# A change to a kernel

A Trainium2 kernel in raw Bass. Each change is traced through the code before it is run; then its result is given, and at the end why.

## The inputs

From the reference program:

~~~python
D_MODEL = 1024
BATCH = 1
SEQ = 512
DEPTH = 4
N_MIXERS = 3
N_HYENA = (DEPTH + 2) // 3
N_ATTN = (DEPTH + 1) // 3
N_POOL = DEPTH // 3
EPS = 1e-6
HY_ORDER = 2
HY_SHORT = 3
HY_EMB = 33
HY_BANDS = (HY_EMB - 1) // 2
HY_FW = 64
HY_INNER = 2
HY_TARGET = 1e-2
HY_FAST_PCT = 0.3
HY_SLOW_PCT = 1.5
HY_MIN_DECAY = math.log(HY_TARGET) / HY_SLOW_PCT
HY_MAX_DECAY = math.log(HY_TARGET) / HY_FAST_PCT
HEAD_DIM = 64
N_HEADS = D_MODEL // HEAD_DIM
N_KV = N_HEADS // 4
GROUP = N_HEADS // N_KV
WINDOW = 128
BLOCK = 128
REL_BUCKETS = 32
REL_MAX_DIST = 128
POOL_WINDOWS = (2, 4, 8, 16)
POOL_GROUP = D_MODEL // len(POOL_WINDOWS)
D_FF = -(-8 * D_MODEL // (3 * 256)) * 256
DEPTH_2 = 1
GRID_W = 64
CTX_LEN = 256
N_MOD = 6
GDN_HEADS = 8
GDN_DK = 128
GDN_DV = 128
GDN_CONV = 5
GDN_CHUNK = 64
DT_MIN = 0.001
DT_MAX = 0.1
GDN_QKV_W = GDN_HEADS * (2 * GDN_DK + GDN_DV)
MLA_HEADS = 8
MLA_Q_LORA = 384
MLA_KV_LORA = 256
MLA_NOPE = 128
MLA_ROPE = 64
MLA_V = 128
Q_BLOCK = 128
def setup_inputs(seed=0):
    out = dict(first_inputs(seed))
    for name, value in second_inputs(seed + 1).items():
        if name != "x":
            out[name + "_2"] = value
    return out
def setup_inputs(seed=0):
    import zlib
    import numpy as np
    out = dict(_drawn_inputs(seed))
    spreads = {}
    factors = {'norm_mix': 3.016,
     'hy_b_in': 4.097,
     'hy_conv_b': 3.91,
     'hy_f_b1': 4.809,
     'hy_f_bi': 2.696,
     'hy_f_freq': 8.0,
     'at_q_gain': 8.0,
     'at_k_gain': 8.0,
     'at_sink': 8.0,
     'pl_b': 4.071,
     'pl_scale': 4.428,
     'ctx_2': 5.533,
     'b_mod_2': 7.116,
     'norm_attn_2': 8.0,
     'norm_mlp_2': 26.87,
     'gdn_out_norm_2': 26.031,
     'mla_q_a_norm_2': 23.404,
     'mla_kv_a_norm_2': 30.733,
     'w_uq_2': 3.117,
     'q_norm_2': 24.578,
     'k_norm_2': 26.15}
    for name, (base, spread) in spreads.items():
        noise = np.random.default_rng([zlib.crc32(name.encode()), seed]).standard_normal(out[name].shape)
        drawn = base * np.exp(spread * noise) if base else spread * noise
        out[name] = jnp.asarray(drawn.astype(out[name].dtype))
    for name, factor in factors.items():
        out[name] = (out[name] * factor).astype(out[name].dtype)
    return out
~~~

## The kernel

This version passes the check below. Parts that the changes do not touch are left out, as marked.

~~~python
from contextlib import ExitStack
import math
import numpy as np
import concourse.bass as bass
from concourse import mybir
F32 = mybir.dt.float32
F32R = mybir.dt.float32r
ALU = mybir.AluOpType
ACT = mybir.ActivationFunctionType
AX_X = mybir.AxisListType.X
P = 128
T = 512
TC = 256
D = 1024
DT = D // P
# ... lines 16 to 19 left out
RING = 4
LINE = 64
HEAD_GAP = 32
SLOT = 17 * P
BANKS = 4
NB = T // P
HEADS, KVH, HD = 16, 4, 64
# ... lines 27 to 31 left out
UNITS = 2 * CH
# ... lines 33 to 42 left out
    at, out = 0, {}
# ... lines 44 to 74 left out
SUB = 32
# ... lines 76 to 86 left out
FWD = [("cos", r, 1) for r in range(4)] + [("sin", r, 1) for r in range(4)] + [
    ("cos", 2, -1), ("cos", 3, -1), ("sin", 1, -1), ("sin", 2, -1)]
SIGNAL_PAIRS = ((("cos", 0), ("cos", 2)), (("sin", 0), ("sin", 2)), (("cos", 1), ("cos", 3)), (("sin", 1), ("sin", 3)))
FILTER_PAIRS = (
    (0, (("cos", 0, 1), ("cos", 2, 1)), (("cos", 1, 1), ("cos", 3, 1))),
# ... lines 92 to 97 stand in the diff
SINE_BLOCKS = (0, 3, 6)
MOD_AFTER, MOD_SUMS, MOD_OUT = 3, range(5, 9), 10
def first_block_blocks():
    out = []
    for layer in range(DEPTH):
        kind, s = layer % 3, layer // 3
# ... lines 104 to 111 left out
        half = []
# ... lines 113 to 129 left out
    at, out = 0, []
# ... lines 131 to 134 left out
def schedule_of(stages=99):
    out = []
    for layer in range(DEPTH):
        kind, s = layer % 3, layer // 3
# ... lines 139 to 147 left out
    at, out = 0, {}
    for name, arg in schedule:
# ... lines 150 to 188 left out
    acc, aux = {}, {}
# ... lines 190 to 221 left out
    for name, arg in schedule:
# ... lines 223 to 225 left out
def build_program(nc, stream, vecs, tabs, tabs2, x_in, ctx_in, first_mods, scratch, x_keep, diag, solved_t, solved_n, out, schedule):
# ... lines 227 to 229 left out
    with ExitStack() as stack:
        def sb(name, shape):
            return stack.enter_context(nc.sbuf_tensor(name, shape, F32))
        def sem(name):
            return stack.enter_context(nc.semaphore(name))
# ... lines 235 to 241 left out
        with nc.sbuf_tensor("xn_r", [P, DT, T], F32R) as xn_r:
            pass
        xn = sb("xn", [P, DT, T])
        with nc.sbuf_tensor("ring_r", [P, RING, SLOT], F32R) as ring_r:
            pass
        ring = sb("ring", [P, RING, SLOT])
        vec = lines("vec", NVEC)
        tab = lines("tab", NTAB)
        ones = lines("ones", P)
        ident = lines("ident", P)
# ... lines 252 to 256 left out
        with nc.sbuf_tensor("at_whi", [P, 2, 2 * DT * P], F32R) as at_whi:
            pass
        spectrum2 = sb("spectrum2", [P, 8, 512])
        with nc.sbuf_tensor("work", [P, WORK], F32) as work:
# ... lines 261 to 281 left out
        out_hi = [hyena_parts["out_hi"][:, 0], hyena_parts["out_hi"][:, 1], hyena_parts["hyena_hi"][:], halves_of[2][1]]
# ... lines 283 to 318 left out
        fwd = {name: TB("fwd")[:, P * j:P * (j + 1)] for j, name in enumerate(FWD)}
# ... lines 320 to 327 left out
        landed = [sem(f"landed{i}") for i in range(RING)]
        acc_full = sem("acc_full")
        acc_drained = [sem(f"acc_drained{b}") for b in range(BANKS)]
        aux_full = sem("aux_full")
        aux_drained = [sem(f"aux_drained{b}") for b in range(BANKS)]
# ... lines 333 to 340 left out
        conv_done = sem("conv_done")
        arg_set = sem("arg_set")
        sine_set = sem("sine_set")
# ... lines 344 to 352 stand in the diff
        hy_x_out = sem("hy_x_out")
        hy_x_back = sem("hy_x_back")
# ... lines 355 to 413 left out
        whi_set = sem("whi_set")
        wlo_set = sem("wlo_set")
        plain_set = sem("plain_set")
        xhi_set = sem("xhi_set")
        gate_tmp, h_tmp = xn[:, 0:2, :], xn[:, 2:4, :]
        hy, sines, filt, u_tm, U, tmpE, ctmp, zbias = carve(
# ... lines 420 to 427 stand in the diff
        redu = u_tm[:, 0:2, :]
        sine_in = u_tm[:, 2:4, :]
        pbuf = (zbias.rearrange("p a b -> p (a b)")[:, 0:T + 2], ctmp[:, 1].rearrange("p a b -> p (a b)")[:, 0:T + 2])
        K = (xn, spectrum2)
        brow = tmpE[0:HEADS, 0, :]
        (qk, v_tm, PT, o_at, bias, sq_qk, root_qk, L, top, inv_sum) = carve(
# ... lines 434 to 436 left out
        hc, o_gdn, gates = carve((DT, TC), (DT, T), (8, UNITS * GH))
# ... lines 438 to 471 left out
        at = 4 * MK
# ... lines 473 to 482 left out
        def bank(t, aux=False):
            return banks[t % BANKS + (BANKS if aux else 0)]
# ... lines 485 to 490 left out
        def _(sp):
# ... lines 492 to 508 left out
                    n["acc"] += tiles
# ... lines 510 to 512 left out
                    n["acc"] += tiles
# ... lines 514 to 531 left out
            def hyena(s):
# ... lines 533 to 558 left out
            def mod(_):
# ... lines 560 to 566 left out
            def gdn(_):
# ... lines 568 to 571 left out
                for t in range(LAST):
# ... lines 573 to 594 left out
                    for d in range(2):
                        rows = slice(32 * d, 32 * d + 24)
                        us = slice(CH * d, CH * (d + 1))
                        natural, turned = (solved_t, solved_n) if d == 0 else (solved_n, solved_t)
# ... lines 599 to 632 left out
        def _(pool):
# ... lines 634 to 641 left out
                    n["aux"] += tiles
# ... lines 643 to 695 left out
            def merge(_):
                first = starts[("merge", 0)]
                for j in range(16):
# ... lines 699 to 701 left out
                    nc.gpsimd.tensor_tensor(ring_r[:, w, 0:2 * DT * P], ring[:, w, 0:2 * DT * P], merge_whi[j % 2][:],
                                            ALU.subtract).then_inc(wlo_set, 1)
            def hyena(s):
                first = starts[("hyena", s)]
                def low_weights(k, high):
                    n["split"] += 1
                    pool.wait_ge(whi_set, n["split"])
                    w = ring[:, k % RING, 0:2 * DT * P]
                    nc.gpsimd.tensor_tensor(ring_r[:, k % RING, 0:2 * DT * P], w, high, ALU.subtract).then_inc(wlo_set, 1)
                for b in range(12):
                    low_weights(first + IN_BLOCK[b], in_hi[b])
                def decay(i):
                    k, at = ((first + 12, 22), (first + 14, 32), (first + 16, 40), (first + 17, 52))[i]
                    pool.wait_ge(landed[k % RING], 16 * (k // RING + 1))
                    factor = ring[:, k % RING, 0:2048].rearrange("p (a b) -> p a b", a=4)
                    for r in range(4):
                        t = n["acc"] + at + 2 * r
                        pool.wait_ge(acc_drained[t % BANKS], t // BANKS + 1)
                        pool.wait_ge(acc_drained[(t + 1) % BANKS], (t + 1) // BANKS + 1)
                        pair = filt[:, :, r, :]
                        nc.gpsimd.tensor_tensor(pair, pair, factor[:, r:r + 1, :].broadcast_to([P, 2, 512]),
                                                ALU.mult).then_inc(filt_set, 1)
# ... lines 724 to 735 stand in the diff
                n["hyena"] += 1
                n["aux"] += 3 + 4 * (1 + 8 + 4 + 8) + 4
                n["acc"] += 76
            def attention(s):
                first = starts[("attention", s)]
                for b in range(11):
                    n["split"] += 1
                    pool.wait_ge(whi_set, n["split"])
                    w = (first + b) % RING
                    nc.gpsimd.tensor_tensor(ring_r[:, w, 0:2 * DT * P], ring[:, w, 0:2 * DT * P], at_whi[:, b % 2, :],
                                            ALU.subtract).then_inc(wlo_set, 1)
# ... lines 747 to 754 left out
            run({"norm": count(2), "hyena": hyena,
                 "attention": attention, "pool": passes(0, 2 * DT), "ffn": split("ffn", FT + 2 * DT), "mod": nothing,
                 "modulate": lambda which: n.update(aux=n["aux"] + (2 if which else 3)), "decays": count(2),
                 "gdn": gdn, "mla": nothing, "merge": merge,
                 "mlp": split("mlp", 6 * DT)}, schedule)
# ... lines 760 to 766 stand in the diff
                k = blk.take()
                pe.wait_ge(landed[blk.place(k)], 16 * (blk.turn(k) + 1))
                return ring[:, blk.place(k), :].rearrange("p (w m) -> p w m", m=P)
            def open_acc():
                t = acc.take()
                if t >= BANKS:
                    pe.wait_ge(acc_drained[acc.place(t)], acc.turn(t))
                return bank(t)
            def open_aux():
                t = aux.take()
                if t >= BANKS:
                    pe.wait_ge(aux_drained[aux.place(t)], aux.turn(t))
                return bank(t, aux=True)
# ... lines 780 to 817 left out
            def split_pair(hi, lo, rhs, rhs_lo, ready, first, between=None):
                pair = [(open_acc(), at) for at in (0, DT)]
# ... lines 820 to 855 left out
            def hyena(s):
# ... lines 857 to 866 left out
                def block(high, x_high, x_low, ready):
                    k = blk.take()
                    n["split"] += 1
                    pe.wait_ge(wlo_set, n["split"])
# ... lines 871 to 877 left out
                def first_half(j):
                    k = blk.take()
                    n["split"] += 1
                    pe.wait_ge(wlo_set, n["split"])
# ... lines 882 to 884 left out
                    for at in (0, DT):
# ... lines 886 to 890 left out
                            mm(b[:], lo[:, at + m, :], z_hi[:, m, :], start=False, stop=False)
# ... lines 892 to 897 stand in the diff
                        mm(b[:], hi[:, at + m, :], z_lo[:, m, :], start=False, stop=False)
# ... lines 899 to 901 left out
                def turns(i):
                    o, c = i // 2, i % 2
                    for r in range(4):
                        b = open_aux()
                        for ct in range(4):
                            if o:
                                t = first_row[i - 2] + ct
                                pe.wait_ge(acc_drained[acc.place(t)], acc.turn(t) + 1)
# ... lines 910 to 934 stand in the diff
                        inverse_tile(b, ct, 2)
                    pe.wait_ge(prod_set, n["prod"] + 2)
                    for b, ct in zip(tiles, cts):
                        inverse_tile(b, ct, 1)
                        inverse_tile(b, ct, 3).then_inc(full_, 1)
# ... lines 940 to 950 left out
                blk.take()
# ... lines 952 to 966 stand in the diff
                    else:
                        begun = first_half(0) + first_half(1)
                    if i == 0:
                        pe.wait_ge(*later[0])
# ... lines 971 to 976 stand in the diff
                        inverse(i, open_aux, aux_full, range(2, 4))
                for parts in begun:
                    second_half(*parts)
                for j in range(2, 4):
                    block(out_hi[j], z_hi, z_lo, None)
# ... lines 982 to 985 left out
            def taps_of(c, w3):
                w3 = w3.rearrange("p w m -> p (w m)")[:, 512 * c:512 * (c + 1)]
                for r in range(4):
                    for kind in range(2):
                        mm(open_acc()[:], sines[:, kind, P * r:P * (r + 1)], w3, start=True, stop=True).then_inc(acc_full, 1)
# ... lines 991 to 1009 stand in the diff
                def halves(j):
                    k = blk.take()
                    n["split"] += 1
                    pe.wait_ge(wlo_set, n["split"])
# ... lines 1014 to 1050 left out
                turned = {}
# ... lines 1052 to 1085 left out
                for j in range(7, 11):
# ... lines 1087 to 1091 left out
                    pair = [(open_acc(), at) for at in (0, DT)]
# ... lines 1093 to 1132 left out
            def mod(_):
# ... lines 1134 to 1155 left out
            def decays(_):
# ... lines 1157 to 1173 left out
                half = CH * GH
# ... lines 1175 to 1269 left out
                def turns(h, j3):
                    b = a_tile("turn", h, j3)
                    for j in range(4):
                        u = 4 * j3 + j
                        at = chunk_at(u % CH)
                        src = kbuf[h % 3] if u < CH else cv[:, 2, :]
                        ins = nc.tensor.transpose(b[:, j * P:(j + 1) * P], src[:, at:at + P], ident[:])
                    ins.then_inc(a_full, 1)
# ... lines 1278 to 1449 left out
            def mla(_):
                pe.wait_ge(head_set, GH)
                first_acc, first_aux = acc.n, aux.n
                half = TB2("half").rearrange("p (d i) -> p d i", d=2)
# ... lines 1454 to 1527 left out
                def mod(j):
                    assert aux.n - first_aux == MLA_AUX["mod", j]
                    mod_block(mod_col[j % 2:j % 2 + 1])
                def turned(k):
                    pe.wait_ge(mprob_set, k + 1)
                    for j, cs in enumerate((range(4), range(4, CH))):
                        b = aux_tile(("t", k, j))
                        for c in cs:
                            at = c - cs.start
                            ins = nc.tensor.transpose(b[:, P * at:P * (at + 1)], Pm[:, k % 2, chunk(c)], ident[:])
                        ins.then_inc(aux_full, 1)
# ... lines 1539 to 1608 left out
            b = open_aux()
            mm(b[0:HEADS, :], V("rel_table", 0, HEADS, rows=33), TB("onehot")[0:33, :], start=True, stop=True).then_inc(aux_full, 1)
            run({"norm": norm, "hyena": hyena, "attention": attention, "pool": pool_mixer, "ffn": ffn, "mod": mod,
                 "modulate": modulate, "decays": decays, "gdn": gdn, "mla": mla, "merge": merge,
                 "mlp": mlp}, schedule[1:])
# ... lines 1614 to 1620 stand in the diff
                count[which.name] = count.get(which.name, 0) + 1
                ins.then_inc(which, 1)
                act.wait_ge(which, count[which.name])
            def drain(ins, t, in_aux=False):
                which = (aux_drained if in_aux else acc_drained)[t % BANKS]
                ins.then_inc(which, 1)
                act.wait_ge(which, t // BANKS + 1)
            def step(ins):
                n["step"] += 1
                ins.then_inc(act_step, 1)
                act.wait_ge(act_step, n["step"])
            def full(tally, which):
                t = tally.take()
                act.wait_ge(which, t + 1)
                return t
            ends = []
            def split(stage, arg, j):
                k = starts[(stage, arg)] + j
                cols = blocks[k][2]
                act.wait_ge(landed[k % RING], 16 * (k // RING + 1))
# ... lines 1641 to 1721 left out
            def hyena(s):
                n["xn"] += DT
                small = VEC[f"hy_small{s}"][0]
                def sine_layer(j):
# ... lines 1726 to 1730 left out
                    act.wait_ge(arg_set, n["arg"])
                    dst = sine_in[0:64, j, :] if j < 2 else sines[:, 0, :]
                    signal(go(dst, redu[0:rows, 1, :], ACT.Sin), sine_set)
                def shorts(j):
                    t = full(acc, acc_full)
                    n["conv"] += 1
                    if n["conv"] > 2:
                        act.wait_ge(conv_done, n["conv"] - 2)
                    drain(go(pbuf[j % 2][:, 1:T + 1], bank(t)[:], ACT.Identity,
                       bias=V(f"hy_b_in{s}", j)), t)
                def high_z(m, t, drained):
                    act.wait_ge(drained[t % BANKS], t // BANKS + 1)
                    signal(go(z_hi[:, m, :], hy[:, 16 + m, :], ACT.Copy), z_hi_set)
                def taps():
                    for pq in range(4):
# ... lines 1746 to 1761 stand in the diff
                        drain(go(u_tm[:, r, :], bank(t, aux=True)[:], ACT.Copy), t, True)
                first = acc.n
                for j in range(22):
                    if j == 18:
                        act.dma_start(x_keep.rearrange("(k p) t -> p k t", p=P), x[:]).then_inc(hy_x_out, 16)
                    if j % 2 == 0:
                        act.wait_ge(acc_full, first + j)
                        high_weights(starts[("hyena", s)] + IN_BLOCK[j // 2 + 1], in_hi[j // 2 + 1])
# ... lines 1770 to 1804 stand in the diff
                            high_weights(starts[("hyena", s)] + 18 + j, out_hi[j])
# ... lines 1806 to 1811 stand in the diff
                aux.n += 4
                act.wait_ge(acc_full, acc.n + 2)
                high_weights(starts[("hyena", s)] + 21, out_hi[3])
                acc.n += DT
            odd_tiles = []
            def spectra(pairs_):
                for _ in range(pairs_):
                    j = len(odd_tiles)
                    t = full(aux, aux_full)
                    if len(odd_tiles) >= 2:
                        o = odd_tiles[-2]
                        act.wait_ge(aux_drained[aux.place(o)], aux.turn(o) + 1)
                    odd_tiles.append(aux.take())
                    drain(go(tmpE[:, j % 2, :], bank(t, aux=True)[:], ACT.Copy), t, True)
            def attention(s):
# ... lines 1827 to 1831 left out
                def root(t):
# ... lines 1833 to 1836 left out
                    signal(go(root_qk[:, t % 2, :], bank(a, aux=True)[:], ACT.Sqrt, bias=eps_col,
                       scale=1.0 / HD), root_set)
# ... lines 1839 to 1908 left out
            def mod(_):
# ... lines 1910 to 1941 left out
            def gdn(_):
# ... lines 1943 to 1949 left out
                def latent(t, slot):
# ... lines 1951 to 1954 left out
                    if name[0] == "cq":
                        dst, sq, gain = cq[:, name[1], :], cq_sq[:, name[1], :], V("q_a_norm", name[1])
                    elif name[0] == "ckv":
                        dst, sq, gain = ckv_raw[:, name[1], part], ckv_sq[:, name[1], part], None
                    else:
                        last = A_AT["kk", GH - 1, CH - 1]
                        act.wait_ge(a_drained[last % 3], last // 3 + 1)
                        dst, sq, gain = krot[:, part], krsq[:, part], None
# ... lines 1963 to 2048 left out
            def mla(_):
                first_acc, first_aux = acc.n, aux.n
                def squared(dst, sq, gain=None):
# ... lines 2052 to 2059 left out
                def exps(k):
                    act.wait_ge(max_set, k + 1)
                    for j, part in enumerate((KSEQ, KCTX)):
                        t = full(acc, acc_full)
                        drain(go(Pm[:, k % 2, part], bank(t)[:, 0:part.stop - part.start], ACT.Exp, bias=mtop[:, k % 2, 3:4],
                                 scale=q_scale[:, k:k + 1], accum_out=mtop[:, k % 2, 4 + j:5 + j]), t)
# ... lines 2066 to 2151 left out
            drain(go(brow, bank(t, aux=True)[0:HEADS, :], ACT.Copy), t, True)
            act.dma_start(scratch, brow.unsqueeze(1).broadcast_to([HEADS, P, T])).then_inc(bias_rows_out, 16)
# ... lines 2154 to 2159 left out
            act.wait_ge(acc_drained[acc.place(t)], acc.turn(t) + 1)
            act.dma_start(out.rearrange("(k p) t -> p k t", p=P), x[:]).then_inc(out_done, 16)
# ... lines 2162 to 2168 stand in the diff
                count[which.name] = count.get(which.name, 0) + 1
                ins.then_inc(which, 1)
                dve.wait_ge(which, count[which.name])
            def drain(ins, t, in_aux=False):
                which = (aux_drained if in_aux else acc_drained)[t % BANKS]
                ins.then_inc(which, 1)
                dve.wait_ge(which, t // BANKS + 1)
            def step(ins):
                n["step"] += 1
                ins.then_inc(vec_step, 1)
                dve.wait_ge(vec_step, n["step"])
            def full(tally, which):
                t = tally.take()
                dve.wait_ge(which, t + 1)
                return t
            def low(k, high=x_hi, out_=x_lo):
                n["xhi"] += 1
                dve.wait_ge(xhi_set, n["xhi"])
# ... lines 2187 to 2220 left out
            def fold(k):
# ... lines 2222 to 2261 left out
            def ffn(layer):
                for half in range(2):
                    for f in range(FT // 2):
                        gate = gate_tmp[:, f % 2, :]
# ... lines 2266 to 2281 left out
            def hyena(s):
# ... lines 2283 to 2298 left out
                def stack_sines():
                    n["arg"] += 3
                    dve.wait_ge(sine_set, n["arg"])
# ... lines 2302 to 2304 left out
                def shorts(j):
                    t = acc.take()
                    dve.wait_ge(acc_drained[acc.place(t)], acc.turn(t) + 1)
                    pb, c = pbuf[j % 2], ctmp[:, 0, 1, :]
# ... lines 2309 to 2318 stand in the diff
                def norms(i):
                    c = i % 2
                    t = full(aux, aux_full)
                    signal(tt_(pass_bias, bank(t, True)[:, 0:4], V(f"hy_bias{s}", 4 * i, 4), ALU.mult), pass_bias_set)
                    drain(nc.vector.reciprocal(invn[:, 4 * c:4 * c + 4], bank(t, True)[:, 0:4]), t, True)
                for j in range(22):
                    if j % 2 == 0 and j // 2 in SINE_BLOCKS:
                        sine_layer(SINE_BLOCKS.index(j // 2))
                    if j == 2 * SINE_BLOCKS[-1] + 3:
# ... lines 2328 to 2386 stand in the diff
                blk.n += 22
            def four_classes(cs):
                tt_(U[:, 4:8, cs], U[:, 0:4, cs], partner[:, :, cs], ALU.subtract)
                step(tt_(U[:, 0:4, cs], U[:, 0:4, cs], partner[:, :, cs], ALU.add))
            def crossed(ker, cs):
                tt_(partner[:, :, cs], U[:, 1:8:2, cs], ker[:, 1:8:2, cs], ALU.mult)
                tt_(cross[:, :, cs], U[:, 0:6:2, cs], ker[:, 1:7:2, cs], ALU.mult)
                step(tt_(cross3[:, :, cs], U[:, 6:7, cs], ker[:, 7:8, cs], ALU.mult))
# ... lines 2395 to 2402 stand in the diff
                low, high = U[:, 0:4, cs], U[:, 4:8, cs]
                step(tt_(high, low, high, ALU.subtract))
                step(stt(low, low, 2.0, high, ALU.mult, ALU.subtract))
                first, second = U[:, 0:2, cs], U[:, 2:4, cs]
                step(tt_(second, first, second, ALU.subtract))
                signal(stt(first, first, 2.0, second, ALU.mult, ALU.subtract), prod_set)
# ... lines 2409 to 2425 stand in the diff
                for j in range(12):
                    t = acc.take()
                    a = aux.take()
                    n["root"] += 1
                    dve.wait_ge(root_set, n["root"])
                    drain(nc.vector.reciprocal(root_qk[:, j % 2, :], root_qk[:, j % 2, :]), a, True)
                    dve.wait_ge(aux_drained[aux.place(a)], aux.turn(a) + 1)
                    drain(stt(qk[:, j, :], bank(t)[:], V("at_gain", 0 if j < 8 else 1), root_qk[:, j % 2, :],
                              ALU.mult, ALU.mult), t)
                acc.n += NB
                def logits(u):
# ... lines 2437 to 2441 left out
                    for hh in range(4):
                        t = full(acc, acc_full)
                        drain(stt(L[u % 3][:, hh, 0:W], bank(t)[:, 0:W], HD ** -0.5, bias[:, 4 * g + hh, j0:j0 + W],
                                  ALU.mult, ALU.add), t)
                        dve.wait_ge(acc_drained[acc.place(t)], acc.turn(t) + 1)
# ... lines 2447 to 2495 left out
            def mod(_):
# ... lines 2497 to 2519 left out
            def modulate(which):
                shift, scale = (0, DT) if which == 0 else (3 * DT, 4 * DT)
# ... lines 2522 to 2550 left out
            def decays(_):
# ... lines 2552 to 2569 left out
                half = UNITS * GH
# ... lines 2571 to 2587 left out
            def gdn(_):
                def pair_of(j, h, s):
                    first, second = s * GH + h, CH * GH + back(s) * GH + h
# ... lines 2591 to 2964 left out
    at = np.cumsum([0, 3 * D, D, 16, 16, 384, 256, 64, 2 * D])
    qkv, z, beta, decay, cq, ckv, rope, gates = [w[:, at[j]:at[j + 1]] for j in range(8)]
# ... lines 2967 to 2974 left out
    for pair in range(4):
        h0, h1 = 2 * pair, 2 * pair + 1
        tiles = [uq[:, :, h0, :P], uq[:, :, h1, :P], np.concatenate([uq[:, :, h0, P:], uq[:, :, h1, P:]], axis=2),
                 ukv[:, :, h0, :P], ukv[:, :, h1, :P], np.concatenate([ukv[:, :, h0, P:], ukv[:, :, h1, P:]], axis=2)]
# ... lines 2979 to 2999 left out
        lo, hi = np.clip(t - r, 0, T), np.clip(t + r + 1, 0, T)
# ... lines 3001 to 3010 left out
    for name, (at, n) in spec.items():
# ... lines 3012 to 3079 left out
        for half in range(2):
# ... lines 3081 to 3086 left out
    half = np.zeros((P, 2, P))
# ... lines 3088 to 3100 left out
    for (name, rows, cols), at in zip(blocks, offsets):
# ... lines 3102 to 3113 left out
def kernel(**inputs):
    import concourse.bacc as _bacc
    from concourse.bass_utils import run_bass_kernel_spmd as _run
    ins = arrays_of(inputs)
# ... lines 3118 to 3120 left out
    x_keep = nc.dram_tensor("x_keep", (D, T), F32, kind="Internal").ap()
    diag, solved_t, solved_n = [nc.dram_tensor(name, (UNITS, 4, SUB, SUB), F32, kind="Internal").ap()
# ... lines 3123 to 3127 left out
~~~

## The check

Each version is built for the chip and then run in the instruction-level simulator with its race detector on. The run must end, and the outputs must be finite and agree with the reference within bounds. A version can fail by a data race, a semaphore race, a deadlock, NaN or inf, wrong values, a read of memory that it has not written, or a refusal by the build. The simulator fills memory that was never written with NaN and refuses most reads of bytes that still belong to an earlier tile.

## Change 1, to the kernel above

~~~diff
--- before.py
+++ after.py
@@ -92,6 +92,7 @@
     (1, (("sin", 0, 1), ("sin", 2, 1)), (("sin", 1, 1), ("sin", 3, 1))),
     (0, (("cos", 0, 1), ("cos", 2, -1)), (("sin", 3, 1), ("sin", 1, -1))),
     (1, (("sin", 0, 1), ("sin", 2, -1)), (("cos", 1, 1), ("cos", 3, -1))))
+SINE_PAIRS, COSINE_PAIRS = (1, 3), (0, 2)
 INVERSE_SLOTS = ((0, 1), (4, 6), (2, 3), (7, 5))
 PAIRS = 4
 MOD_BLOCKS = {("mla", 0): 16}
@@ -344,9 +345,9 @@
         stack_set = sem("stack_set")
         mags_set = sem("mags_set")
         abs_set = sem("abs_set")
+        wlo_rest_set = sem("wlo_rest_set")
         filt_set = sem("filt_set")
         pass_bias_set = sem("pass_bias_set")
-        pass_diag_set = sem("pass_diag_set")
         o_hi_set = sem("o_hi_set")
         o_lo_set = sem("o_lo_set")
         prod_set = sem("prod_set")
@@ -420,8 +421,7 @@
             (24, T), (2, T), (2, 4, 512), (4, 512), (8, 512), (2, 512), (2, 2, T), (2, T))
         invn = small_t[:, 16:16 + DT]
         pass_bias = small_t[:, 28:32]
-        pass_diag = zbias.rearrange("p a (b c) -> p a b c", b=4)
-        mags, mags2 = x[:, 0:4, :], x[:, 4:8, :]
+        mags = x.rearrange("p (r k) t -> p r k t", k=2)
         partner = ctmp.rearrange("p a b c -> p (a b) c")
         cross = TB("cross").rearrange("p (g c) -> p g c", g=3)
         cross3 = kbuf2[:, 0:512].unsqueeze(1)
@@ -724,12 +724,17 @@
                 decay(0)
                 decay(1)
                 for i in range(2):
-                    pool.wait_ge(mags_set, 4 * n["hyena"] + i + 2)
+                    pool.wait_ge(prod_set, 10 * n["hyena"] + 2 * (i + 1))
                     decay(i + 2)
-                t = n["acc"] + 67
-                pool.wait_ge(acc_drained[t % BANKS], t // BANKS + 1)
-                for b in range(2):
-                    low_weights(first + 18 + b, out_hi[b])
+                pool.wait_ge(prod_set, 10 * n["hyena"] + 6)
+                n["split"] += 2
+                for half, which in ((0, wlo_set), (1, wlo_rest_set)):
+                    for b in range(2):
+                        k = (first + 18 + b) % RING
+                        pool.wait_ge(whi_set, n["split"] - 1 + b)
+                        lo, w, hi = [v.rearrange("p (a k m) -> p a k m", a=2, k=DT)[:, :, 4 * half:4 * half + 4, :] for v in (
+                            ring_r[:, k, 0:2 * DT * P], ring[:, k, 0:2 * DT * P], out_hi[b])]
+                        nc.gpsimd.tensor_tensor(lo, w, hi, ALU.subtract).then_inc(which, 1)
                 pool.wait_ge(z_lo_set, DT * (n["hyena"] + 1))
                 for b in range(2, 4):
                     low_weights(first + 18 + b, out_hi[b])
@@ -760,7 +765,7 @@
         @block.tensor
         def _(pe):
             blk, acc, aux = Tally(RING), Tally(BANKS), Tally(BANKS)
-            n = dict(xn=0, sq=0, fold=0, sine=0, filt=0, mags=0, prod=0, diag=0, qk=0, qksq=0, v=0, probs=0, pooled=0,
+            n = dict(xn=0, sq=0, fold=0, sine=0, filt=0, mags=0, prod=0, qk=0, qksq=0, v=0, probs=0, pooled=0,
                      silu=0, unit=0, recur=0, level=0, sqm=0, prob=0, split=0, hid=0, mod=0, turned=0)
             mm = nc.tensor.matmul
             def weights():
@@ -892,6 +897,7 @@
                         out.append((b, hi, lo, at))
                     return out
                 def second_half(b, hi, lo, at):
+                    pe.wait_ge(wlo_rest_set, 2 * (s + 1))
                     for m in range(4, DT):
                         pe.wait_ge(z_lo_set, DT * s + m + 1)
                         mm(b[:], hi[:, at + m, :], z_hi[:, m, :], start=False, stop=False)
@@ -910,25 +916,20 @@
                             ins = nc.tensor.transpose(b[:, ct * P:(ct + 1) * P], hy[:, 16 + 4 * c + ct, r:T:4], ident[:])
                         ins.then_inc(aux_full, 1)
                     n["turned"] = aux.n
-                def signal_spectra():
+                def signal_spectra(pairs_):
                     for t in range(n["turned"] - 4, n["turned"]):
                         pe.wait_ge(aux_drained[aux.place(t)], aux.turn(t) + 1)
-                    for pair in SIGNAL_PAIRS:
-                        for kind, r in pair:
+                    for j in pairs_:
+                        for kind, r in SIGNAL_PAIRS[j]:
                             mm(open_aux()[:], fwd[kind, r, 1], u_tm[:, r, :], start=True, stop=True).then_inc(aux_full, 1)
                 def inverse_tile(b, ct, r):
                     for k in range(2):
                         ins = mm(b[:, P * r:P * (r + 1)], U[:, INVERSE_SLOTS[r][k], ct * P:(ct + 1) * P], inv[:, r, k, :],
-                                 start=False, stop=(r == 3 and k == 1))
+                                 start=(k == 0), stop=(k == 1))
                     return ins
                 def inverse(i, tiles_of, full_, cts):
                     first_row[i] = acc.n
                     tiles = [tiles_of() for _ in cts]
-                    for b, ct in zip(tiles, cts):
-                        n["diag"] += 1
-                        pe.wait_ge(pass_diag_set, n["diag"])
-                        mm(b[:], pass_diag[:, i % 2, ct], hy[:, 16 + 4 * (i % 2) + ct, :].rearrange("c (h r) -> c r h", r=4),
-                           start=True, stop=False)
                     pe.wait_ge(prod_set, n["prod"] + 1)
                     for b, ct in zip(tiles, cts):
                         inverse_tile(b, ct, 0)
@@ -952,15 +953,14 @@
                 later = weights_later()
                 blk.take()
                 blk.take()
+                pe.wait_ge(conv_done, 24 * s + 20)
+                turns(0)
                 filter_spectra()
-                magnitudes()
                 taps_of(1, w3)
+                signal_spectra((2, 3))
                 pe.wait_ge(conv_done, 24 * (s + 1))
-                turns(0)
                 for i in range(4):
-                    signal_spectra()
-                    if i:
-                        magnitudes()
+                    signal_spectra((0, 1))
                     if i < 3:
                         filter_spectra()
                         turns(i + 1)
@@ -971,6 +971,7 @@
                     if i < 2:
                         taps_of(i, later[1])
                     if i < 3:
+                        signal_spectra((2, 3))
                         inverse(i, open_acc, acc_full, range(4))
                     else:
                         inverse(i, open_aux, aux_full, range(2))
@@ -991,19 +992,32 @@
             def filter_spectra():
                 n["filt"] += 4
                 pe.wait_ge(filt_set, n["filt"])
-                for kind, even, odd in FILTER_PAIRS:
-                    for terms in (even, odd):
-                        b = open_aux()
-                        for j, term in enumerate(terms):
-                            ins = mm(b[:], fwd[term], filt[:, kind, term[1], :], start=(j == 0), stop=(j == 1))
-                        ins.then_inc(aux_full, 1)
+                def tile(kind, terms, skip):
+                    b = open_aux()
+                    for j, term in enumerate(terms):
+                        ins = mm(b[:], fwd[term], filt[:, kind, term[1], :], start=(j == 0), stop=(j == 1 and not skip))
+                    if skip:
+                        pe.wait_ge(pass_bias_set, n["mags"])
+                        for ct in range(4):
+                            ins = mm(b[:, ct * P:(ct + 1) * P], pass_bias[:, ct:ct + 1].broadcast_to([P, P]), ident[:],
+                                     start=False, stop=(ct == 3))
+                    ins.then_inc(aux_full, 1)
+                for j in SINE_PAIRS:
+                    kind, even, odd = FILTER_PAIRS[j]
+                    tile(kind, even, False)
+                    tile(kind, odd, False)
+                magnitudes()
+                for j in COSINE_PAIRS:
+                    kind, even, odd = FILTER_PAIRS[j]
+                    tile(kind, odd, False)
+                    tile(kind, even, True)
             def magnitudes():
                 n["mags"] += 1
                 pe.wait_ge(mags_set, n["mags"])
                 b = open_aux()
                 for ct in range(4):
                     for r in range(4):
-                        ins = mm(b[:, ct:ct + 1], mags[:, r, ct * P:(ct + 1) * P], ones[:, 0:1],
+                        ins = mm(b[:, ct:ct + 1], mags[:, r, 0, ct * P:(ct + 1) * P], ones[:, 0:1],
                                  start=(r == 0), stop=(r == 3))
                 ins.then_inc(aux_full, 1)
             def attention(s):
@@ -1614,7 +1628,7 @@
         @block.scalar
         def _(act):
             acc, aux, blk = Tally(BANKS), Tally(BANKS), Tally(RING)
-            n = dict(xn=0, squared=0, max=0, step=0, sq=0, root=0, conv=0, arg=0, pair=0, plain=0, filt=0, diag=0)
+            n = dict(xn=0, squared=0, max=0, step=0, sq=0, root=0, conv=0, arg=0, pair=0, plain=0, filt=0)
             go = nc.scalar.activation
             count = {}
             def signal(ins, which):
@@ -1746,16 +1760,6 @@
                         for kind in range(2):
                             t = full(acc, acc_full)
                             drain(go(filt[:, kind, pq, :], bank(t)[:], ACT.Copy), t)
-                def magnitudes():
-                    n["filt"] += 4
-                    act.wait_ge(filt_set, n["filt"])
-                    signal(go(mags, filt[:, 0], ACT.Abs), abs_set)
-                    signal(go(mags2, filt[:, 1], ACT.Abs), abs_set)
-                def diagonals(i):
-                    n["diag"] += 1
-                    act.wait_ge(pass_bias_set, n["diag"])
-                    for ct in range(4):
-                        signal(go(pass_diag[:, i % 2, ct, :], ident[:], ACT.Copy, scale=pass_bias[:, ct:ct + 1]), pass_diag_set)
                 def turned():
                     for r in range(4):
                         t = full(aux, aux_full)
@@ -1770,35 +1774,40 @@
                     if j % 2 == 0 and j // 2 in SINE_BLOCKS:
                         sine_layer(SINE_BLOCKS.index(j // 2))
                     shorts(j)
+                def absolutes(rs):
+                    for r in rs:
+                        n["filt"] += 1
+                        act.wait_ge(filt_set, n["filt"])
+                        signal(go(mags[:, r], filt[:, :, r, :], ACT.Abs), abs_set)
                 taps()
-                for j in range(22, 24):
-                    shorts(j)
+                shorts(22)
+                act.wait_ge(hy_x_out, 16 * (s + 1))
+                absolutes(range(4))
+                shorts(23)
                 act.wait_ge(stack_set, s + 1)
                 act.wait_ge(bias_rows_out, 16)
-                act.wait_ge(hy_x_out, 16 * (s + 1))
-                magnitudes()
-                spectra(4)
-                aux.n += 1
-                act.wait_ge(aux_full, aux.n)
+                def filter_spectra():
+                    spectra(2)
+                    aux.n += 1
+                    spectra(2)
+                turned()
+                filter_spectra()
                 taps()
-                act.wait_ge(conv_done, n["conv"])
-                turned()
+                spectra(2)
                 for i in range(4):
-                    spectra(4)
-                    if i:
-                        aux.n += 1
-                        act.wait_ge(aux_full, aux.n)
-                    if i == 3:
-                        act.dma_start(x[:], x_keep.rearrange("(k p) t -> p k t", p=P)).then_inc(hy_x_back, 16)
                     if i < 3:
-                        magnitudes()
-                        spectra(4)
-                        diagonals(i)
+                        absolutes(range(2))
+                    else:
+                        for m in range(3):
+                            high_z(m, acc.n - 4 + m, acc_drained)
+                    spectra(2)
+                    if i < 3:
+                        absolutes(range(2, 4))
+                        filter_spectra()
                         turned()
                     else:
-                        diagonals(i)
-                        for m in range(4):
-                            high_z(m, acc.n - 4 + m, acc_drained)
+                        high_z(3, acc.n - 1, acc_drained)
+                        act.dma_start(x[:], x_keep.rearrange("(k p) t -> p k t", p=P)).then_inc(hy_x_back, 16)
                         high_weights(starts[("hyena", s)] + 20, out_hi[2])
                     if i == 2:
                         for j in range(2):
@@ -1806,6 +1815,7 @@
                     if i < 2:
                         taps()
                     if i < 3:
+                        spectra(2)
                         acc.n += 4
                 for m in range(4, DT):
                     high_z(m, aux.n + m - 4, aux_drained)
@@ -2162,7 +2172,7 @@
         @block.vector
         def _(dve):
             acc, aux, blk = Tally(BANKS), Tally(BANKS), Tally(RING)
-            n = dict(sq=0, step=0, root=0, arg=0, exp=0, conv=0, xn=0, erow=0, ediff=0, sqm=0, xhi=0, mod=0, abs=0, silu=0)
+            n = dict(sq=0, step=0, root=0, arg=0, exp=0, conv=0, xn=0, erow=0, ediff=0, sqm=0, xhi=0, mod=0, abs=0, pair=0, silu=0)
             tt_, ts_, stt = nc.vector.tensor_tensor, nc.vector.tensor_scalar, nc.vector.scalar_tensor_tensor
             count = {}
             def signal(ins, which):
@@ -2309,10 +2319,20 @@
                     step(ts_(c, pb[:, 0:T], V(f"hy_conv_w{s}", j), V(f"hy_conv_b{s}", j), ALU.mult, ALU.add))
                     step(stt(c, pb[:, 1:T + 1], V(f"hy_conv_w{s}", 24 + j), c, ALU.mult, ALU.add))
                     signal(stt(hy[:, j, :], pb[:, 2:T + 2], V(f"hy_conv_w{s}", 48 + j), c, ALU.mult, ALU.add), conv_done)
-                def magnitudes():
-                    n["abs"] += 2
+                def magnitudes(r):
+                    n["abs"] += 1
                     dve.wait_ge(abs_set, n["abs"])
-                    signal(tt_(mags, mags, mags2, ALU.max), mags_set)
+                    ins = tt_(mags[:, r, 0, :], mags[:, r, 0, :], mags[:, r, 1, :], ALU.max)
+                    step(ins) if r < 3 else signal(ins, mags_set)
+                def gates(i, ct):
+                    m = 4 * (i % 2) + ct
+                    z, gate = [hy[:, at + m, :].rearrange("c (h r) -> c h r", r=4) for at in (16, 8 * (i // 2))]
+                    t = full(acc, acc_full) if i < 3 else full(aux, aux_full)
+                    y = bank(t, i == 3)[:].rearrange("c (r h) -> c h r", r=4)
+                    drain(stt(z, y, invn[:, m:m + 1], gate, ALU.mult, ALU.mult), t, i == 3)
+                def signals_ahead():
+                    signal_pair(partner[:, 0, :], partner[:, 3, :])
+                    signal_pair(partner[:, 1, :], partner[:, 2, :], True)
                 def low_z(m):
                     dve.wait_ge(z_hi_set, DT * s + m + 1)
                     signal(tt_(z_lo[:, m, :], hy[:, 16 + m, :], z_hi[:, m, :], ALU.subtract), z_lo_set)
@@ -2328,59 +2348,58 @@
                         stack_sines()
                     shorts(j)
                 acc.n += 8
-                for j in range(22, 24):
-                    shorts(j)
-                n["conv"] += 24
-                dve.wait_ge(conv_done, n["conv"])
-                magnitudes()
-                for j in range(4):
+                shorts(22)
+                for r in range(4):
+                    magnitudes(r)
+                shorts(23)
+                aux.n += 4
+                for j in SINE_PAIRS:
                     filter_pair(K[0], j)
                 norms(0)
+                for j in COSINE_PAIRS:
+                    filter_pair(K[0], j)
                 acc.n += 8
-                aux.n += 4
+                signals_ahead()
+                for r in range(2):
+                    magnitudes(r)
                 for i in range(4):
                     c = i % 2
-                    next_ = K[1 - c] if i < 3 else None
-                    signal_pair(0, U[:, 0, :], U[:, 2, :])
-                    signal_pair(1, U[:, 1, :], U[:, 3, :])
-                    signal_pair(2, partner[:, 0, :], partner[:, 3, :])
-                    signal_pair(3, partner[:, 1, :], partner[:, 2, :], True)
+                    signal_pair(U[:, 0, :], U[:, 2, :])
+                    signal_pair(U[:, 1, :], U[:, 3, :])
                     if i < 3:
-                        whole = slice(0, 512)
+                        next_, whole = K[1 - c], slice(0, 512)
                         four_classes(whole)
-                        if i:
-                            norms(i)
+                        for r in range(2, 4):
+                            magnitudes(r)
+                        filter_pair(next_, SINE_PAIRS[0])
                         crossed(K[c], whole)
-                        filter_pair(next_, 0)
-                        filter_pair(next_, 1)
+                        norms(i + 1)
+                        filter_pair(next_, SINE_PAIRS[1])
                         straight(K[c], whole)
-                        filter_pair(next_, 2)
-                        filter_pair(next_, 3)
+                        filter_pair(next_, COSINE_PAIRS[0])
+                        joined(whole, lambda: filter_pair(next_, COSINE_PAIRS[1]))
+                        folded(whole)
                         aux.n += 4
-                        joined(whole)
-                        folded(whole)
-                        magnitudes()
+                        signals_ahead()
+                        if i < 2:
+                            acc.n += 8
+                        for ct in range(4):
+                            if i < 2 and ct < 2:
+                                magnitudes(ct)
+                            gates(i, ct)
                     else:
+                        for m in range(4):
+                            low_z(m)
                         for part in (slice(0, 256), slice(256, 512)):
                             four_classes(part)
-                            if part.start == 0:
-                                norms(i)
-                                for m in range(4):
-                                    low_z(m)
                             crossed(K[c], part)
                             straight(K[c], part)
                             joined(part)
                             folded(part)
-                    if i < 2:
-                        acc.n += 8
-                    for ct in range(4):
-                        m = 4 * c + ct
-                        z, gate = [hy[:, at + m, :].rearrange("c (h r) -> c h r", r=4) for at in (16, 8 * (i // 2))]
-                        t = full(acc, acc_full) if i < 3 else full(aux, aux_full)
-                        y = bank(t, i == 3)[:].rearrange("c (r h) -> c h r", r=4)
-                        drain(stt(z, y, invn[:, m:m + 1], gate, ALU.mult, ALU.mult), t, i == 3)
-                        if i == 3 and ct:
-                            low_z(m - 1)
+                        for ct in range(4):
+                            gates(i, ct)
+                            if ct:
+                                low_z(3 + ct)
                 low_z(DT - 1)
                 dve.wait_ge(hy_x_back, 16 * (s + 1))
                 residual(f"hy_b_out{s}", layer=3 * s)
@@ -2395,8 +2414,10 @@
             def straight(ker, cs):
                 tt_(U[:, 0:8:2, cs], U[:, 0:8:2, cs], ker[:, 0:8:2, cs], ALU.mult)
                 step(tt_(U[:, 1:8:2, cs], U[:, 1:8:2, cs], ker[:, 0:8:2, cs], ALU.mult))
-            def joined(cs):
+            def joined(cs, between=None):
                 tt_(U[:, 0:8:2, cs], U[:, 0:8:2, cs], partner[:, :, cs], ALU.subtract)
+                if between:
+                    between()
                 tt_(U[:, 1:7:2, cs], U[:, 1:7:2, cs], cross[:, :, cs], ALU.add)
                 step(tt_(U[:, 7:8, cs], U[:, 7:8, cs], cross3[:, :, cs], ALU.add))
             def folded(cs):
@@ -2409,17 +2430,20 @@
                 first, second = U[:, 4:6, cs], U[:, 7:5:-1, cs]
                 step(tt_(second, first, second, ALU.subtract))
                 signal(stt(first, first, 2.0, second, ALU.mult, ALU.subtract), prod_set)
-            def pair_tiles(j):
+            def pair_tiles():
+                j = n["pair"]
+                n["pair"] += 1
                 e = aux.take()
                 t = full(aux, aux_full)
                 dve.wait_ge(aux_drained[aux.place(e)], aux.turn(e) + 1)
                 return tmpE[:, j % 2, :], bank(t, True)[:], t
             def filter_pair(dst, j):
-                even, odd, t = pair_tiles(j)
-                tt_(dst[:, j, :], even, odd, ALU.add)
-                drain(tt_(dst[:, j + 4, :], even, odd, ALU.subtract), t, True)
-            def signal_pair(j, total, rest, flipped=False):
-                first, second, t = pair_tiles(j)
+                first, second, t = pair_tiles()
+                tt_(dst[:, j, :], first, second, ALU.add)
+                odd_first = j in COSINE_PAIRS
+                drain(tt_(dst[:, j + 4, :], *((second, first) if odd_first else (first, second)), ALU.subtract), t, True)
+            def signal_pair(total, rest, flipped=False):
+                first, second, t = pair_tiles()
                 tt_(total, first, second, ALU.add)
                 drain(tt_(rest, second, first, ALU.subtract) if flipped else tt_(rest, first, second, ALU.subtract), t, True)
             def attention(s):
~~~

### Trace

1. Hunks in order:
   - `SINE_PAIRS, COSINE_PAIRS` constants are added.
   - `wlo_rest_set` comes in and `pass_diag_set` goes out.
   - `pass_diag` and `mags2` are dropped; `mags` becomes a view of `x` as (r, k, t).
   - Pool: `decay(2)` and `decay(3)` wait on `prod_set`; the low weights of two output blocks are split in halves over `wlo_set` and `wlo_rest_set`.
   - PE: `second_half` waits on `wlo_rest_set`; `signal_spectra` takes pair numbers; the inverse loses the diagonal matmul; `turns(0)` moves up; `filter_spectra` is reordered, with `magnitudes` inside it and the bias added by matmul.
   - ACT: `absolutes` per r replaces `magnitudes`, the diagonals go, and the spectra order changes.
   - DVE: `magnitudes(r)`, `gates` and `signals_ahead` are added, `norms` moves, and pairs take a running index.

2. Pool waits. `folded` signals `prod_set` twice. It runs once for each i below 3 and twice at i=3, which gives 6 + 4 = 10 a layer. The values `10 * n["hyena"] + 2 * (i + 1)` are 2 and 4, and the low weights wait for 6. In-place decay also waits on `acc_drained` of the tap tiles at offsets 40 and 52. PE's acc order is 22 shorts, 8 taps, 2 shorts, 8 taps (32), 8 taps (40), inverse (48), 8 taps (52), inverse (60), inverse (64), outputs (68 to 75). The offsets agree.

3. Split low weights. Each half slices `(a k m)` with k of 4 and increments its own semaphore twice. `second_half` waits for `2 * (s + 1)`, and `n["split"] - 1 + b` gives the two `whi_set` values in turn. Consistent.

4. `mags` over `x`. Is `x` saved before it is overwritten? `act.wait_ge(hy_x_out, 16 * (s + 1))` stands before the first `absolutes`. ACT writes [P, 2, 512] per r, and DVE takes the max into k=0, each r waited with `step`, the last signalling `mags_set`. Sets per layer are the initial one and those finished at i=0, 1, 2. That is four, equal to PE's four `magnitudes` calls. The restoring DMA follows ACT's `aux_full` waits for tiles PE issues after the last magnitude tile, so those reads have ended.

5. Bias matmul. `pass_bias[:, ct:ct + 1].broadcast_to([P, P])` is stationary and `ident` is moving, so the output at (frequency, channel c) is the bias of c. A delta at t=0 has cosine 1 at every frequency and enters the even tile of pairs 0 and 2, both holding `("cos", 0, 1)`. Even−odd keeps its sign through `(second, first) if odd_first`. The group opens with `start` on the first term over the whole bank and adds afterwards, as the Trainium skill's PSUM page requires. Values are right where `pass_bias` is right.

6. Aux tile numbering, counted from `turns(0)` as 0. PE:
   - turns(0): 0–3
   - sine pairs: 4–7
   - magnitudes: 8
   - cosine pairs: 9–12
   - `signal_spectra((2, 3))`: 13–16
   - at i=0, `signal_spectra((0, 1))`: 17–20
   - sine pair 1: 21, 22
   - sine pair 3: 23, 24
   - magnitudes: 25
   - cosine pairs: 26–29

7. ACT against this numbering. `turned()` takes 0–3. `filter_spectra()` takes 4 and 6 as first members, skips 8, then takes 9 and 11. `spectra(2)` takes 13 and 15, and at i=0 `spectra(2)` takes 17 and 19. The next `filter_spectra()` copies 21 and 23, skips 25, and copies 26 and 28. All match PE.

8. DVE against it, prologue. `aux.n += 4`, two sine pairs (4–7), `norms(0)` on 8, two cosine pairs (9–12), `signals_ahead()` (13–16). Match.

9. DVE at i=0. The two `signal_pair` calls take 17–20. `filter_pair(next_, SINE_PAIRS[0])` takes 21 and 22. Then come `crossed` and `norms(i + 1)`, and only after that `filter_pair(next_, SINE_PAIRS[1])`. Which tile does `norms` get? `t = full(aux, aux_full)` takes the next index, 23, which is the even tile of sine pair 3, not magnitude tile 25. No adjustment of `aux.n` stands between them. PE's `for j in SINE_PAIRS:` finishes both pairs before `magnitudes()`, so the orders disagree.

10. Following it. `norms` reads tile 23 as four magnitudes, signals `pass_bias_set`, and drains tile 23, which ACT also drains. `filter_pair` for sine pair 3 then has e=24, t=25. `full` passes once PE fills 25. Next is `dve.wait_ge(aux_drained[aux.place(e)], aux.turn(e) + 1)`, a wait for tile 24 to be drained. Who drains 24? ACT treats it as the second member and only takes its number; DVE was its sole drainer. Tile 20 has given that bank the previous value, and the extra increment went to the bank of 23. DVE stops here.

11. Does PE release it? Tile 25 opens after 21 is drained by ACT, 26 after 22 is drained by DVE, and 27 after 23. The `pass_bias_set` wait is met by the wrong signal. Tile 28 shares a bank with 24 and needs its drain, so PE stops in `open_aux`. ACT finishes 26 and stops at `full` for 28. Pool waits for `prod_set` 2, which DVE never reaches. Nothing else in the printed lines increments that bank's semaphore: a closed cycle on every schedule.

12. Earlier symptoms. Tile 23 is read by ACT and DVE with no order between them, and the bank's `aux_drained` gets increments from both; PE's reopening for 27 can be met by ACT's alone while DVE still reads. Does this overlap in time? ACT copies 23 promptly, while DVE first runs the sine pair and the three `crossed` products. PE must fill 24, 25 and 26 before writing 27. Actual overlap depends on timing; the missing ordering could still be reported as a race.

13. Remaining places. `turns(0)` needs hy rows 16–19, and `conv_done` at `24 * s + 20` covers them. `partner` is written by `signals_ahead` only after `shorts(23)` is waited. `gates` drain acc tiles in PE's order.

14. Weighing. The order of `norms` and the second sine pair in the DVE loop is wrong by two tiles. The certain consequence is that tile 24 is never drained, so DVE, PE, ACT and Pool wait for ever in the first Hyena layer. A race report on tile 23's bank is the rival, but it hangs on timing or on how the detector joins increments. The forecast is a hang.

Verdict before the run: it deadlocks (chance of passing: 3 in 100).

### Result

The version failed with a data race.

~~~text
PsumBankConflict: PSUM bank conflict (core 0): DVE READ(bank5) and the earlier PE WRITE(bank5) both use PSUM bank 5, partitions 0-31, and nothing orders them: the earlier instruction is PE instruction #700 and engine DVE is only synchronized with PE instructions through #678.
Prior Instruction I-3469 :  PE Matmult out=[dt.float32@bank5_set:[[512, 128], [1, 512]]] in=[dt.float32@work_set+14336:[[27648, 128], [1, 512]], dt.float32@tab_set+256:[[5248, 128], [1, 128]]] start_tensor_calc=False stop_tensor_calc=False tile_size=(128, 128) tile_position=(0, 0) 
Current Instruction I-26219 : DVE TensorTensor wait:S[aux_full]>=30 out=[dt.float32@small_t_set+28:[[64, 128], [1, 4]]] in=[dt.float32@bank5_set:[[512, 128], [1, 4]], dt.float32@vec_set+308:[[1216, 128], [1, 4]]] op=AluOpType.mult  update:S[pass_bias_set]++1
~~~

## Trying a fix

Steps 9 and 12 found it: `norms(i + 1)` takes the even tile of sine pair 3. Here that is aux tile 29, hence `aux_full` >= 30; PE #700 already writes the next cosine tile into bank 5. Swapping DVE's two calls to PE's order is the repair.

~~~diff
--- before.py
+++ after.py
@@ -2374,6 +2374,6 @@
                         filter_pair(next_, SINE_PAIRS[0])
                         crossed(K[c], whole)
+                        filter_pair(next_, SINE_PAIRS[1])
                         norms(i + 1)
-                        filter_pair(next_, SINE_PAIRS[1])
                         straight(K[c], whole)
                         filter_pair(next_, COSINE_PAIRS[0])
~~~

Sine pair 3 now takes tiles 23 and 24 of step 6's numbering and `norms` takes 25, so every tile has one drainer and PE's reopening is ordered after the read. PE fills tile 25 without needing `pass_bias_set`, so no new cycle arises. The loop takes as many aux tiles as before. What remains is a hidden fault in the unrun later part, such as the bias values, `mags` reuse or the split low weights. Chance of passing: 82 in 100.

The patched version failed with a data race.

~~~text
RaceCondition: Single-core race (core 0)
WRITE(hyena_hi) without proper synchronization with prior op READ(work) which is PE instruction #976, but this WRITE is only synchronized with PE instructions through #975.
Prior Instruction I-3902 :  PE Matmult wait:S[aux_drained1]>=22 out=[dt.float32@bank5_set:[[512, 128], [1, 512]]] in=[dt.float32@work_set+18432:[[27648, 128], [1, 512]], dt.float32@tab_set+768:[[5248, 128], [1, 128]]] start_tensor_calc=True stop_tensor_calc=True tile_size=(128, 128) tile_position=(0, 0)  update:S[aux_full]++1
Current Instruction I-21469 : ACT Activation wait:S[landed0]>=96 out=[dt.float32r@hyena_hi_set:[[2048, 128], [1, 2048]]] in=[dt.float32@ring_set:[[8704, 128], [1, 2048]], 0, 1, 0] func=ActivationFunctionType.Copy  update:S[whi_set]++1
~~~

### A second try, on top of the first

The first fault is gone and one that it hid now shows. ACT's write is `high_weights` for block 20 into `hyena_hi`, since `landed0` >= 96 means turn 5 of slot 0. PE #976 reads `work` at 18432, which the carve likely makes `u_tm[:, 2, :]`, with `fwd` column 768, `("sin", 2, 1)`: the last signal tile at i=3. `spectra(2)` waits with `full` only for each pair's first member and just numbers the second, so ACT knows PE through #975. Before the change ACT also waited for the magnitude tile behind it; the change removed `aux.n += 1` and `act.wait_ge(aux_full, aux.n)` there. A repair must order ACT after the second member. At i=2 `turned()` already waits for later tiles, so only this place needs it.

~~~diff
--- before.py
+++ after.py
@@ -1809,4 +1809,5 @@
                         high_z(3, acc.n - 1, acc_drained)
                         act.dma_start(x[:], x_keep.rearrange("(k p) t -> p k t", p=P)).then_inc(hy_x_back, 16)
+                        act.wait_ge(aux_full, aux.n)
                         high_weights(starts[("hyena", s)] + 20, out_hi[2])
                     if i == 2:
~~~

At that point `aux.n` counts both members of the last pair, so the wait covers #976 and leaves the numbering alone. PE issues that tile without needing block 20's weights, and its bank is freed by drains already passed, so no cycle arises; `high_z(3, ...)` stays ahead of the wait. Per layer PE's aux count is still 91, as Pool adds. An alias in left-out lines, or wrong values at the end, remains the risk. Chance of passing: 82 in 100.

The patched version passed the check.

The run confirms both orders: each `norms` call takes the magnitude tile, and ACT's write into `hyena_hi` follows the last signal tile's read. The printed carve shapes before `u_tm` add up to 17408, which puts `u_tm[:, 2, :]` at 18432 if the carve packs from the start of `work`; that packing stands in left-out lines. The patch cures both faults and keeps PE's new order. It gives up ACT's freedom to start block 20 before that tile. The first hunk alone removed the bank conflict; the second ran only with it. No chip ran this.

## Why change 1 failed

The rule is in the code: a tile's index and its one drainer must agree across engines. In the loop before the change PE issued `magnitudes()` ahead of `filter_spectra()` and DVE called `norms(i)` ahead of `filter_pair(next_, 0)`, so no filter tile stood between.

The first fault harms a chip too: `norms` reads the wrong tile, and the Trainium skill's PSUM page makes a simultaneous TensorE write and VectorE read of one bank and quadrant a collision error.

The second fault has its own rule: a write into memory under another name must follow the last read of those bytes. A wait on a pair's first member says nothing of the second, even when the counter has been moved past both. The removed magnitude wait had covered that read by accident of order. On a chip the last signal matmul could take in weights in place of the signal.

The trace in hindsight. Step 9 found the first cause; the ranking in step 14 went wrong. It put the hang first as "certain" and said that the race report "hangs on timing or on how the detector joins increments". Step 12 rightly ties only the actual overlap to timing. The missing order is just as certain as the hang: ACT's drain of 23 admits PE to 27, and no wait joins that to DVE's read. The detector needs only unordered accesses, and `norms` executes before the DVE instruction that would block.

Step 11 has the `pass_bias_set` wait met by the wrong signal, but leaves out where that wait stands. In `tile`, the two `fwd[term]` matmuls precede it, so PE can write the bank before `norms(1)` has signalled.

The hang of steps 10 and 11 follows from the code, but no run reached it. The patched version does not have it, since tile 24 is again drained as a second member.

The second fault is in no step. Step 4 tests the `aux_full` waits before the restoring DMA for the reads of `x`, but not before the `high_weights` call next to it, whose target shares bytes with what PE still reads. The removed `act.wait_ge(aux_full, aux.n)` was the line to ask about.

To carry over. When a change reorders consumers of a shared tile counter, match every take to the producer's issue order, and if a tile gets a second drainer, check which later write that early drain admits. For each wait that a change removes, ask which later write into shared bytes it also held back.
